# A change to a kernel

A Trainium2 kernel in Tile. Each change is traced through the code before it is run; then its result is given, and at the end why.

## The inputs

From the reference program:

~~~python
D_MODEL = 1024
BATCH = 1
SEQ = 256
DEPTH = 2
N_MEM = 256
HEAD_DIM = 64
N_MEM_HEADS = 4
MEM_WIDTH = N_MEM_HEADS * HEAD_DIM
CONV_WIDTH = D_MODEL - MEM_WIDTH
CONV_K = 3
N_Q_HEADS = CONV_WIDTH // HEAD_DIM
N_KV_HEADS = 4
GROUP = N_Q_HEADS // N_KV_HEADS
Q_WIDTH = N_Q_HEADS * HEAD_DIM
KV_WIDTH = N_KV_HEADS * HEAD_DIM
A_PROJ = 3 * CONV_WIDTH + MEM_WIDTH
B_PROJ = Q_WIDTH + MEM_WIDTH
WINDOW = 128
BLOCK = 128
REL_BUCKETS = 32
REL_MAX_DIST = 128
D_FF = ((8 * D_MODEL + 3 * 256 - 1) // (3 * 256)) * 256
N_A = DEPTH // 2
N_B = DEPTH - N_A
EPS = 1e-5
N_MIXERS = 2
N_ML_LAYERS = (DEPTH + 1) // 2
N_NSA_LAYERS = DEPTH // 2
RMS_EPS = 1e-6
LN_EPS = 1e-6
NEG_INF = -1e30
ML_INNER = 2 * D_MODEL
ML_HEADS = 4
ML_DH = ML_INNER // ML_HEADS
ML_CONV = 4
ML_QKV_BLK = 4
ML_NBLK = ML_INNER // ML_QKV_BLK
ML_CHUNK = 64
NSA_HEADS = 16
NSA_GROUPS = 4
NSA_HPG = NSA_HEADS // NSA_GROUPS
NSA_DK = 64
NSA_DV = 64
NSA_INNER = NSA_HEADS * NSA_DV
ROPE_DIM = NSA_DK // 4
def setup_inputs(seed=0):
    out = dict(first_inputs(seed))
    for name, value in second_inputs(seed + 1).items():
        if name != "x":
            out[name + "_2"] = value
    return out
def setup_inputs(seed=0):
    import zlib
    import numpy as np
    out = dict(_drawn_inputs(seed))
    spreads = {}
    factors = {'kv_norm': 3.934,
     'b_sinks': 6.75,
     'mem_norm': 7.967,
     'ml_conv_b_2': 3.077,
     'ml_ln_w_2': 5.395,
     'ml_skip_2': 8.0,
     'nsa_norm_2': 8.0,
     'nsa_b_gate_2': 8.0,
     'nsa_cmp_pe_2': 4.659,
     'final_norm_2': 2.957}
    for name, (base, spread) in spreads.items():
        noise = np.random.default_rng([zlib.crc32(name.encode()), seed]).standard_normal(out[name].shape)
        drawn = base * np.exp(spread * noise) if base else spread * noise
        out[name] = __import__('jax').numpy.asarray(drawn.astype(out[name].dtype))
    for name, factor in factors.items():
        out[name] = (out[name] * factor).astype(out[name].dtype)
    return out
~~~

## The kernel

This version passes the check below. Parts that the changes do not touch are left out, as marked.

~~~python
from contextlib import ExitStack
import numpy as np
import concourse.bass as bass
import concourse.tile as tile
from concourse import mybir
from concourse.masks import make_identity
from concourse._compat import with_exitstack
F32 = mybir.dt.float32
F32R = mybir.dt.float32r
AF = mybir.ActivationFunctionType
OP = mybir.AluOpType
AX = mybir.AxisListType
P = 128
S = 256
D = 1024
# ... lines 16 to 24 stand in the diff
    return out
def _phase_b(name, layer, nk, rows=None):
    rows = np.arange(nk * P) if rows is None else rows
    out = []
    for h in range(2):
        for i in range(nk // 2):
# ... lines 31 to 36 stand in the diff
    c = _blocks("a_w_in", 0, np.arange(1536, 2304))
    q = _blocks("a_w_in", 0, np.arange(2304, 2560))
# ... lines 39 to 54 left out
def _swa_blocks():
    k = _blocks("w_kv", None, np.arange(256))
    q = _blocks("b_w_q", 0, np.arange(768))
    m = _blocks("b_w_q", 0, np.arange(768, 1024))
# ... lines 59 to 67 stand in the diff
    return (3584 + 3 * h + b).reshape(-1)
def _nsa_blocks():
    def f(a, n):
        return _blocks("nsa_w_in_2", 0, np.arange(a, a + n))
    q, kc, vc = f(0, 1024), f(1024, 256), f(1280, 256)
    ks, kw, z = f(1536, 256), f(2048, 256), f(2560, 1024)
    gate = [("nsa_w_in_2", 0, _nsa_gate_cols())]
    first = kc + vc + ks + kw + gate
# ... lines 76 to 81 left out
def stream():
# ... lines 83 to 89 left out
    first, kk, rest = _swa_blocks()
    out += _phase_a(first[0])
    out += [("blk", b, 0) for b in kk[0]]
# ... lines 93 to 108 stand in the diff
    ws = np.zeros((len(specs), P, 1024), np.float32)
    def mat(name, layer):
        a = inputs[name]
        return a if layer is None else a[layer]
    for t, (kind, what, i) in enumerate(specs):
        if kind == "grp":
            v = ws[t].reshape(P, 2, 4, P)
            for b, (name, layer, cols) in enumerate(what):
                w = mat(name, layer)[256 * i:256 * i + 256][:, cols]
                v[:, :, b, :len(cols)] = w.reshape(2, P, len(cols)).transpose(1, 0, 2)
        elif kind == "blk":
            name, layer, cols = what
# ... lines 121 to 126 stand in the diff
            w = mat(name, layer)[rows][:, cols]
            v[:, :, :len(cols)] = w.reshape(2, P, len(cols)).transpose(1, 0, 2)
        else:
            v = ws[t].reshape(P, 2, 2, 256)
            w = inputs[what][:, 256 * i:256 * i + 256, 256:512]
            v[...] = w.reshape(2, 2, P, 256).transpose(2, 1, 0, 3)
    return ws
_SM = {}
# ... lines 135 to 141 stand in the diff
NSM = _n
def lay_small(inputs):
    sm = np.zeros((P, NSM), np.float32)
    def put(name, a):
        o, w = _SM[name]
        a = a.reshape(a.shape[0], -1)
        sm[:a.shape[0], o:o + w] = a
    def feat(v):
        return v.reshape(-1, P).T
    put("mem_norm", feat(inputs["mem_norm"]))
    for l in range(2):
        put("mix%d" % l, feat(inputs["norm_mix"][l]))
        put("ffn%d" % l, feat(inputs["norm_ffn"][l]))
    put("kvn", feat(inputs["kv_norm"]))
    put("fin", feat(inputs["final_norm"]))
# ... lines 157 to 167 stand in the diff
    wif = inputs["ml_w_if_2"][0].reshape(3, 4, P, 4, 8)
    put("wif", wif.transpose(2, 0, 1, 3, 4))
    put("sinks", np.broadcast_to(inputs["b_sinks"][0], (P, 12)))
# ... lines 171 to 201 left out
def kernel_body(ctx, tc, ws, xn, xT0, memn, memT0, small, band, rope, gfin, gfin2,
# ... lines 203 to 207 left out
    def dbg(name, ap):
        if dump is not None and name in dump:
            nc.sync.dma_start(dump[name], ap)
# ... lines 211 to 219 stand in the diff
    def acc(name="acc"):
        return bank("acc", name, 4)
    def trb(name="trb"):
        return bank("tr", name, 2)
    def att(name="att"):
        return bank("att", name, 2)
    def chunk(name, dt=F32):
        return cp.tile([P, 260], dt, tag="c", name=name)[:, :S]
    def col(name, w=1):
        return sm.tile([P, w], F32, tag="s%d" % w, name=name)
    def load_w():
        t = cur[0]
        cur[0] += 1
        raw = wp.tile([P, 1024], F32, tag="raw", name="raw")
        nc.sync.dma_start(raw, ws[t])
        hi = wp.tile([P, 1024], F32R, tag="hi", name="hi")
        lo = wp.tile([P, 1024], F32R, tag="lo", name="lo")
        nc.scalar.activation(hi, raw, AF.Copy)
        nc.vector.tensor_tensor(lo, raw, hi, op=OP.subtract)
        return specs[t][0], hi, lo
    smt = const.tile([P, NSM], F32, name="smt")
    def sv(name, i=0, n=1, rows=P):
        o = _SM[name][0]
        return smt[:rows, o + i:o + i + n]
# ... lines 244 to 247 left out
    ident = const.tile([P, P], F32, name="ident")
    make_identity(nc, ident)
    def split(src, name, gain=None):
        hi = chunk(name + "h", F32R)
        lo = chunk(name + "l", F32R)
# ... lines 253 to 260 left out
        hi = big.tile([P, 8, S], F32R, tag="xth", name="xth", bufs=2)
        lo = big.tile([P, 8, S], F32R, tag="xtl", name="xtl", bufs=2)
# ... lines 263 to 270 left out
    def transpose_x(src, tt, half, todo):
        pt = trb("xtp")
        for c in range(4):
            kc = 4 * half + c
            nc.tensor.transpose(pt[:, c * P:(c + 1) * P], src[:, kc * P:(kc + 1) * P], ident)
        for pair, gain in todo:
            for c in range(4):
                kc = 4 * half + c
                split_into(pair[0][:, kc, tt * P:(tt + 1) * P], pair[1][:, kc, tt * P:(tt + 1) * P],
                           pt[:, c * P:(c + 1) * P], gain[:, kc:kc + 1])
    def sumsq(src, half, ss, scale=1.0):
# ... lines 282 to 284 left out
    def rsq(ss, eps):
        v = col("var")
        nc.vector.tensor_tensor(v, ss[:, 0:1], ss[:, 1:2], op=OP.add)
        nc.vector.tensor_scalar(v, v, 1.0 / D, eps, op0=OP.mult, op1=OP.add)
        s = col("std")
# ... lines 290 to 295 stand in the diff
        for tt in range(2):
            nc.tensor.transpose(pt[:, tt * P:(tt + 1) * P], cols2[tt].to_broadcast([P, P]), ident)
        rb = wk.tile([P, S], F32, tag="rb", name="rb", bufs=2)
        nc.scalar.activation(rb, pt[:, :S], AF.Copy)
        rb8 = None
        if scale8:
            rb8 = wk.tile([P, S], F32, tag="rb8", name="rb8", bufs=2)
            nc.scalar.activation(rb8, pt[:, :S], AF.Copy, scale=0.125)
        return rb, rb8
    def mm3(o, lh, ll, rh, rl, start, stop):
# ... lines 306 to 311 stand in the diff
            kind, hi, lo = load_w()
            assert kind == "grp"
            for k2 in range(2):
                kc = 2 * i + k2
# ... lines 316 to 322 left out
    def proj_blk(pair, kinds, evac):
        for kd in kinds:
            kind, hi, lo = load_w()
            assert kind == "blk"
            a = acc()
            for kc in range(8):
# ... lines 329 to 334 stand in the diff
        for i in range(ntile):
            tiles.append(load_w())
        def one(i, tt):
            _, hi, lo = tiles[i]
            for k2 in range(2):
                kc = 2 * i + k2
                lh, ll = lhs(kc)
                o = k2 * 512
                s = slice(tt * P, tt * P + P)
                nc.tensor.matmul(accs[tt][:, :n], lh[:, s], hi[:, o:o + n], start=kc == 0, stop=False)
                nc.tensor.matmul(accs[tt][:, :n], lh[:, s], lo[:, o:o + n], start=False, stop=False)
                nc.tensor.matmul(accs[tt][:, :n], ll[:, s], hi[:, o:o + n], start=False,
                                 stop=kc == 2 * ntile - 1)
# ... lines 348 to 353 stand in the diff
            evac(tt, accs[tt][:, :n])
    x = [big.tile([P, D], F32, tag="x%d" % tt, name="x%d" % tt) for tt in range(2)]
    def residual(lhs, ntile, after):
        for h in range(2):
            def ev(tt, p, h=h):
                xs = x[tt][:, 512 * h:512 * h + 512]
# ... lines 360 to 365 stand in the diff
            self.pair = xt_pair()
            self.todo = [(self.pair, gain)]
            if gain2 is not None:
# ... lines 369 to 391 left out
    for kc in range(8):
# ... lines 393 to 395 left out
    for tt in range(2):
# ... lines 397 to 401 left out
    mrb, _ = bcast_row(mr)
# ... lines 403 to 406 left out
        for hh in range(2):
# ... lines 408 to 412 left out
    accs = [acc() for _ in range(4)]
    for i in range(4):
        _, hi, lo = load_w()
# ... lines 416 to 429 left out
    for tt in range(2):
# ... lines 431 to 434 left out
    for kc in range(8):
        split_into(nm0.pair[0][:, kc], nm0.pair[1][:, kc], xti[:, kc], sv("mix0", kc))
    for tt in range(2):
# ... lines 438 to 441 left out
    def softmax_tail(pr, sums, extra=None):
        rs = col("rs", 2)
# ... lines 444 to 455 stand in the diff
            for hh in range(2):
# ... lines 457 to 471 stand in the diff
            lg = pl.rearrange("p (h k) -> p h k", h=2)
            nc.vector.tensor_reduce(mx, lg, axis=AX.X, op=OP.max, negate=True)
            for hh in range(2):
# ... lines 475 to 481 stand in the diff
                v = MV[kb, l][:, (2 * b + hh) * 64:(2 * b + hh) * 64 + 64]
                nc.tensor.matmul(po[64 * hh:64 * hh + 64, :S], v, pts[kb][:, hh], start=kb == 0, stop=kb == 1)
        yT[6 + b] = split(po[:, :S], "ym")
    yT = [None] * 8
    tmp = {}
    def ev_a(kd, p):
        k, i = kd
# ... lines 489 to 495 stand in the diff
            nc.gpsimd.tensor_tensor(c, c, nm0.rb, op=OP.mult)
            tmp["c"] = c
        elif k == "u":
# ... lines 499 to 501 left out
            w = [sv("aconv", tap * 6 + i) for tap in range(3)]
            nc.scalar.activation(cv, v, AF.Copy, scale=w[2])
            nc.vector.scalar_tensor_tensor(cv[:, 1:], v[:, :S - 1], w[1], cv[:, 1:], op0=OP.mult, op1=OP.add)
# ... lines 505 to 517 stand in the diff
            k, i = kd
            t = chunk("ff")
            nc.vector.tensor_tensor(t, p, nm.rb, op=OP.mult)
# ... lines 521 to 529 left out
    nm = Norm(sv("ffn0", 0, 8), 1e-5)
# ... lines 531 to 540 left out
    y1 = [None] * 8
    def ev_b(kd, p):
# ... lines 543 to 550 left out
                nc.vector.tensor_tensor(KO[g][64:128], p[s], nm1.rb[s], op=OP.mult)
            return
# ... lines 553 to 579 stand in the diff
            for hh in range(2):
                h = 2 * i + hh
                nc.vector.tensor_tensor_reduce(pr[hh], lg[:, hh], bandt[h][:, S - n:], -1.0,
                                               nsink[:, h:h + 1], OP.add, OP.min, mx[:, hh:hh + 1])
                nc.scalar.activation(pr[hh], pr[hh], AF.Exp, scale=-1.0, bias=mx[:, hh:hh + 1],
                                     accum_out=sums[:, hh:hh + 1])
            es = col("es", 2)
            nc.vector.tensor_tensor(es, mx, sv("sinks", 2 * i, 2), op=OP.add)
# ... lines 588 to 601 stand in the diff
        b = chunk("band")
        nc.sync.dma_start(b, band[:, h])
        bandt.append(b)
    gft = big.tile([P, D], F32, tag="gf", name="gft", bufs=1)
    nc.sync.dma_start(gft, gfin.to_broadcast([P, D]))
    first, kk, rest = _swa_blocks()
    proj_a(nm1.pair, first[1], ev_b)
    proj_blk(nm1.pair2, kk[1], ev_b)
    def ev_v(tt, p):
# ... lines 611 to 620 stand in the diff
    nml = Norm(gml, 1e-5, final=True)
    ffn(1, nm, nml)
# ... lines 623 to 649 stand in the diff
    nc.gpsimd.memset(ones4, 1.0)
    mskT = const.tile([P, S], F32, name="mskT")
    nc.gpsimd.memset(mskT, 0.0)
    nc.gpsimd.affine_select(out=mskT[:, 0:P], in_=mskT[:, 0:P], compare_op=OP.is_ge, fill=NEG, base=0,
                            pattern=[[1, P]], channel_multiplier=-1)
    mskN = const.tile([P, S], F32, name="mskN")
    nc.gpsimd.memset(mskN, 0.0)
    nc.gpsimd.affine_select(out=mskN[:, P:S], in_=mskN[:, P:S], compare_op=OP.is_ge, fill=NEG, base=0,
                            pattern=[[-1, P]], channel_multiplier=1)
    xin = [None] * 16
    xc = [None] * 16
# ... lines 661 to 695 stand in the diff
            a = chunk("xin")
            nc.vector.tensor_tensor(a, p, nml.rb, op=OP.mult)
            cv = chunk("xc")
            w = [sv("mconv", tap * 16 + c) for tap in range(4)]
            nc.scalar.activation(cv, a, AF.Copy, scale=w[3])
            for d in range(1, 4):
                nc.vector.scalar_tensor_tensor(cv[:, d:], a[:, :S - d], w[3 - d], cv[:, d:],
                                               op0=OP.mult, op1=OP.add)
# ... lines 704 to 723 stand in the diff
        rt = chunk("rt")
        nc.gpsimd.memset(rt, 0.0)
        row = [chunk("row")[0:4] for i in range(5)]
        ip, xf, e, lf, bc = row
        nc.vector.tensor_scalar(ip, pr[0:4, 0:S], sv("bi", rows=4), None, op0=OP.add)
        nc.vector.tensor_scalar(xf, pr[0:4, S:2 * S], sv("bf", rows=4), None, op0=OP.add)
        nc.vector.scalar_tensor_tensor(e, xf, -1.0, xf, op0=OP.mult, op1=OP.max)
        nc.scalar.activation(e, e, AF.Exp, scale=-1.0)
        nc.vector.tensor_scalar(e, e, 1.0, None, op0=OP.add)
        nc.scalar.activation(lf, e, AF.Ln)
        nc.vector.scalar_tensor_tensor(lf, xf, 0.0, lf, op0=OP.min, op1=OP.subtract)
        nc.vector.tensor_tensor_scan(bc, ones4, lf, 0.0, OP.mult, OP.add)
        nc.vector.tensor_tensor(rt[0:4], ip, bc, op=OP.subtract)
        nc.vector.tensor_tensor_scan(e, rt[0:4], rt[0:4], 0.0, OP.max, OP.max)
# ... lines 738 to 743 stand in the diff
        nc.scalar.activation(RC, pt[:, :S].rearrange("p (t c) -> p t c", t=2), AF.Copy)
    yml = [None] * 16
    def ml_score(t):
        pm = trb("mb")
        for tt in range(2):
            nc.tensor.transpose(pm[:, tt * P:(tt + 1) * P],
                                RC[:, tt, 32 + t:33 + t].to_broadcast([P, P]), ident)
        w0 = chunk("w0")
        w1 = chunk("w1")
        nc.vector.tensor_tensor(w0, pm[:, 0:S], mskT, op=OP.add)
# ... lines 754 to 759 stand in the diff
        for c in range(4):
            nc.tensor.matmul(pq[:, S:S + P], kt[4 * t + c][:, P:S], xc[4 * t + c][:, P:S],
                             start=c == 0, stop=c == 3)
# ... lines 763 to 768 stand in the diff
            for h, n in enumerate((257, 256)):
                nc.tensor.matmul(pn[h][:, :n], w0[:, tt * P:(tt + 1) * P], vnat[0, t, h][:, :n],
# ... lines 771 to 778 left out
            rd = col("rd")
# ... lines 780 to 785 left out
            nc.vector.tensor_scalar(v, v, 1e-6, None, op0=OP.add)
            nc.scalar.activation(v, v, AF.Sqrt)
            nc.vector.reciprocal(v, v)
            nc.vector.tensor_tensor(rd, rd, v, op=OP.mult)
            nb = col("nb")
            nc.vector.tensor_scalar(nb, mv[:, 0:1], rd, -1.0, op0=OP.mult, op1=OP.mult)
            hn[tt] = wk.tile([P, 512], F32, tag="hn", name="hn", bufs=2)
# ... lines 793 to 798 stand in the diff
                for tt in range(2):
                    o = ii * S + tt * P
                    i = 2 * hp + ii
                    nc.tensor.transpose(pt[:, o:o + P], hn[tt][:, i * P:(i + 1) * P], ident)
            for ii in range(2):
                c = 4 * t + 2 * hp + ii
                y = chunk("yml")
                nc.scalar.activation(y, pt[:, ii * S:(ii + 1) * S], AF.Copy, scale=sv("mlw", c))
# ... lines 807 to 815 stand in the diff
        w1t.append([])
# ... lines 817 to 826 left out
    nc.gpsimd.affine_select(out=cmask, in_=cmask, compare_op=OP.is_ge, fill=NEG, base=-31,
                            pattern=[[P, 2], [-16, 16]], channel_multiplier=1)
    valid = const.tile([P, 1], F32, name="valid")
    nc.gpsimd.memset(valid, 1.0)
    nc.gpsimd.affine_select(out=valid, in_=valid, compare_op=OP.is_ge, fill=0.0, base=-31,
                            pattern=[[1, 1]], channel_multiplier=1)
# ... lines 833 to 838 left out
    for br in ("ks", "kw"):
# ... lines 840 to 856 left out
    yn = [None] * 8
    ptc = [None] * 4
    def rope_to(q, outs):
# ... lines 860 to 864 left out
        for o, s in outs:
            nc.vector.tensor_tensor(o, a[s], sh[s], op=OP.add)
# ... lines 867 to 891 stand in the diff
        nc.scalar.activation(KCM[0:64, :, 0], kv4, AF.Copy)
        nc.scalar.activation(KCM[64:128, :, 1], kv4, AF.Copy)
        pv = att("vcmp")
# ... lines 895 to 899 left out
        for g in range(4):
            for hh in range(4):
                nc.scalar.activation(VCM[g][32 * hh:32 * hh + 16, hh * 64:hh * 64 + 64],
                                     pv[32 * hh:32 * hh + 16, g * 64:g * 64 + 64], AF.Copy)
    def cmp_group(g):
        pl = att("clg")
        for tt in range(2):
            for pp in range(2):
                o = tt * 64 + pp * 32
                nc.tensor.matmul(pl[:, o:o + 32], qn[2 * g + pp][:, tt * P:(tt + 1) * P],
                                 KCM[:, g].rearrange("p h c -> p (h c)"), start=True, stop=True)
        sc = wk.tile([P, 2, 4, 16], F32, tag="csc", name="csc", bufs=2)
        nc.vector.tensor_tensor(sc, pl[:, 0:P].rearrange("p (t h c) -> p t h c", t=2, h=4),
                                cmask.unsqueeze(2).to_broadcast([P, 2, 4, 16]), op=OP.add)
        mx = sm.tile([P, 2, 4], F32, tag="cmx", name="cmx")
        nc.vector.tensor_reduce(mx, sc, axis=AX.X, op=OP.max)
        nc.vector.tensor_tensor(sc, sc, mx.unsqueeze(3).to_broadcast([P, 2, 4, 16]), op=OP.subtract)
        nc.scalar.activation(sc, sc, AF.Exp)
        su = sm.tile([P, 2, 4], F32, tag="csu", name="csu")
        nc.vector.tensor_reduce(su, sc, axis=AX.X, op=OP.add)
        nc.vector.reciprocal(su, su)
        nc.vector.tensor_tensor(su, su, gate[:, :, 4 * g:4 * g + 4], op=OP.mult)
# ... lines 922 to 927 stand in the diff
        ptc[g] = chunk("ptc")
# ... lines 929 to 941 stand in the diff
                for hh in range(2):
                    nc.vector.tensor_tensor_reduce(pr[hh], lg[:, hh], mskN[:, S - n:], -1.0, -NEG,
# ... lines 944 to 947 left out
                nc.vector.reciprocal(rs, sums)
                h0 = 16 * (1 + b) + 2 * i
# ... lines 950 to 963 stand in the diff
        yn[i] = split(y, "yn")
    def ev_n(kd, p):
        k, i = kd
        rb = nmn.rb
        if k in ("kc", "vc"):
            for g in (2 * i, 2 * i + 1):
                s = slice(64 * (g % 2), 64 * (g % 2) + 64)
# ... lines 971 to 977 stand in the diff
            outs = []
# ... lines 979 to 982 left out
        elif k == "g":
# ... lines 984 to 986 left out
            pt = trb("gtp")
# ... lines 988 to 997 left out
        else:
            szn[i] = chunk("szn")
# ... lines 1000 to 1008 stand in the diff
        for b in range(2):
# ... lines 1010 to 1016 left out
    def last(tt, h):
        sumsq(x[tt], h, fss[tt])
        if h == 1:
            r = rsq(fss[tt], 1e-6)
            for hh in range(2):
                xs = x[tt][:, 512 * hh:512 * hh + 512]
# ... lines 1023 to 1029 stand in the diff
    def tr(a):
        return np.ascontiguousarray(a[0].T.reshape(8, P, S).transpose(1, 0, 2))
# ... lines 1032 to 1046 left out
def kernel(**inputs):
# ... lines 1048 to 1052 left out
    for name, a in lay_inputs(inputs).items():
        arrays["in_%s_dram" % name] = a
        args.append(nc.dram_tensor("in_%s_dram" % name, a.shape, mybir.dt.from_np(a.dtype),
# ... lines 1056 to 1061 left out
~~~

## The check

Each version is built for the chip and then run in the instruction-level simulator with its race detector on. The run must end, and the outputs must be finite and agree with the reference within bounds. A version can fail by a data race, a semaphore race, a deadlock, NaN or inf, wrong values, a read of memory that it has not written, or a refusal by the build. The simulator fills memory that was never written with NaN and refuses most reads of bytes that still belong to an earlier tile. Tile gives a tile its slot at its first write; tiles of one tag take their slots in the order in which the code first writes them, while other ready work may be reordered; a deadlock over slots is found when the kernel is built. The race detector takes semaphore waits and drains, with what follows from them, as order. Queue order serves between TensorE's matmuls and transposes, except in the row-tile case below; on another engine it does not order a compute instruction's write after an earlier compute instruction's read, whatever the distance. It also counts as data races, when nothing orders them, two engines on one PSUM bank and 32-partition quadrant, reads included; two matmuls from different row tiles of one tiling mode into one bank and quadrant; and two Pool instructions in which different Q7 cores both read or both write the same 16 partitions, the cores being counted from each operand's start partition. A wait on an engine's compute instruction covers its earlier compute instructions. Most reads of SBUF or PSUM bytes last written under another tensor's name are refused, padding included.

## Change 1, to the kernel above

~~~diff
--- before.py
+++ after.py
@@ -16,9 +16,6 @@
 NEG = -1.0e30
 def _blocks(name, layer, cols):
     return [(name, layer, np.asarray(cols[i:i + P])) for i in range(0, len(cols), P)]
-def _ml_perm():
-    t, j, n = np.meshgrid(np.arange(4), np.arange(4), np.arange(128), indexing="ij")
-    return (512 * t + 4 * n + j).reshape(-1)
 def _phase_a(blocks):
     out = [("grp", blocks[:4], i) for i in range(4)]
     out += [("blk", b, 0) for b in blocks[4:]]
@@ -31,6 +28,9 @@
             out.append(("row", (name, layer, rows[i * 256:(i + 1) * 256],
                                 np.arange(512 * h, 512 * h + 512)), i))
     return out
+OUT_ORDER = [6, 7, 0, 1, 2, 3, 4, 5]
+def _phase_k(name, order):
+    return [("rowk", (name, 0, k), 0) for k in order]
 def _a_in_blocks():
     u = _blocks("a_w_in", 0, np.arange(0, 768))
     b = _blocks("a_w_in", 0, np.arange(768, 1536))
@@ -59,9 +59,8 @@
     first = m + q[0:2], [("m", 0), ("m", 1), ("q", 0), ("q", 1)]
     return first, (k, [("k", 0), ("k", 1)]), (q[2:], [("q", i) for i in range(2, 6)])
 def _ml_blocks():
-    pm = _ml_perm()
-    x = _blocks("ml_w_in_2", 0, pm)
-    z = _blocks("ml_w_in_2", 0, 2048 + pm)
+    x = _blocks("ml_w_in_2", 0, np.arange(2048))
+    z = _blocks("ml_w_in_2", 0, np.arange(2048, 4096))
     return x + z, [("x", i) for i in range(16)] + [("z", i) for i in range(16)]
 def _nsa_gate_cols():
     h, b = np.meshgrid(np.arange(16), np.arange(3), indexing="xy")
@@ -93,16 +92,16 @@
     out += [("row", ("w_kv", None, np.arange(i * 256, i * 256 + 256), np.arange(256, 512)), i)
             for i in range(4)]
     out += [("blk", b, 0) for b in rest[0]]
-    out += _phase_b("b_w_out", 0, 8)
+    out += _phase_k("b_w_out", OUT_ORDER)
     out += _phase_a(_ffn_blocks(1)[0]) + _phase_b("w_down", 1, 22)
     out += _phase_a(_ml_blocks()[0])
-    out += _phase_b("ml_w_out_2", 0, 16, _ml_perm())
+    out += _phase_k("ml_w_out_2", range(16))
     first, rest = _nsa_blocks()
     out += _phase_a(first[0])
     vcols = np.concatenate([np.arange(1792, 2048), np.arange(2304, 2560)])
     out += [("row", ("nsa_w_in_2", 0, np.arange(i * 256, i * 256 + 256), vcols), i) for i in range(4)]
     out += [("blk", b, 0) for b in rest[0]]
-    out += _phase_b("nsa_w_out_2", 0, 8)
+    out += _phase_k("nsa_w_out_2", range(8))
     return out
 def lay_stream(inputs):
     specs = stream()
@@ -121,6 +120,9 @@
             v = ws[t].reshape(P, 8, P)
             w = mat(name, layer)[:, cols]
             v[:, :, :len(cols)] = w.reshape(8, P, len(cols)).transpose(1, 0, 2)
+        elif kind == "rowk":
+            name, layer, k = what
+            ws[t] = mat(name, layer)[k * P:(k + 1) * P]
         elif kind == "row":
             name, layer, rows, cols = what
             v = ws[t].reshape(P, 2, 512)
@@ -135,7 +137,7 @@
 _n = 0
 for _name, _w in (("mem_norm", 8), ("mix0", 8), ("mix1", 8), ("ffn0", 8), ("ffn1", 8), ("kvn", 8),
                   ("fin", 8), ("mln", 8), ("nsan", 8), ("aconv", 18), ("mconv", 64), ("mcb", 16),
-                  ("mlw", 16), ("mskip", 16), ("wq", 64), ("wk", 64), ("wv", 64), ("wif", 384),
+                  ("mlw", 16), ("mskip", 16), ("wq", 64), ("wk", 64), ("wv", 64), ("wvt", 64), ("wif", 384),
                   ("sinks", 12), ("bgate", 1), ("bi", 1), ("bf", 1), ("pe", 32)):
     _SM[_name] = (_n, _w)
     _n += _w
@@ -157,11 +159,12 @@
     put("mln", feat(inputs["ml_norm_2"][0]))
     put("nsan", feat(inputs["nsa_norm_2"][0]))
     put("aconv", inputs["a_conv_w"][0].reshape(3, 6, P).transpose(2, 0, 1))
-    pm = _ml_perm()
-    put("mconv", inputs["ml_conv_w_2"][0][:, pm].reshape(4, 16, P).transpose(2, 0, 1))
-    put("mcb", feat(inputs["ml_conv_b_2"][0][pm]))
-    put("mlw", feat(inputs["ml_ln_w_2"][0][pm]))
-    put("mskip", feat(inputs["ml_skip_2"][0][pm]))
+    put("mconv", inputs["ml_conv_w_2"][0].reshape(4, 16, P).transpose(2, 0, 1))
+    put("mcb", feat(inputs["ml_conv_b_2"][0]))
+    put("mlw", feat(inputs["ml_ln_w_2"][0]))
+    put("mskip", feat(inputs["ml_skip_2"][0]))
+    wv = inputs["ml_w_v_2"][0].transpose(0, 2, 1).reshape(16, P, 4)
+    put("wvt", wv.transpose(1, 0, 2))
     for name in ("q", "k", "v"):
         w = inputs["ml_w_%s_2" % name][0].reshape(4, P, 4, 4)
         put("w" + name, w.transpose(1, 0, 2, 3))
@@ -211,9 +214,10 @@
     const = ctx.enter_context(tc.tile_pool(name="const", bufs=1))
     wp = ctx.enter_context(tc.tile_pool(name="wp", bufs=4))
     big = ctx.enter_context(tc.tile_pool(name="big", bufs=1))
-    cp = ctx.enter_context(tc.tile_pool(name="cp", bufs=66))
+    cp = ctx.enter_context(tc.tile_pool(name="cp", bufs=61))
     wk = ctx.enter_context(tc.tile_pool(name="wk", bufs=2))
     sm = ctx.enter_context(tc.tile_pool(name="sm", bufs=8))
+    dr = ctx.enter_context(tc.tile_pool(name="dr", bufs=1, space=bass.MemoryType.DRAM))
     ps = ctx.enter_context(tc.tile_pool(name="ps", bufs=1, space=bass.MemoryType.PSUM))
     def bank(tag, name, bufs):
         return ps.tile([P, 512], F32, tag=tag, name=name, bufs=bufs)
@@ -290,6 +294,9 @@
         nc.scalar.activation(s, v, AF.Sqrt)
         r = col("rst")
         nc.vector.reciprocal(r, s)
+        nc.vector.tensor_scalar(v, v, r, r, op0=OP.mult, op1=OP.mult)
+        nc.vector.tensor_scalar(v, v, -0.5, 1.5, op0=OP.mult, op1=OP.add)
+        nc.vector.tensor_tensor(r, r, v, op=OP.mult)
         return r
     def bcast_row(cols2, scale8=False):
         pt = trb("rbp")
@@ -306,6 +313,16 @@
         nc.tensor.matmul(o, lh, rh, start=start, stop=False)
         nc.tensor.matmul(o, lh, rl, start=False, stop=False)
         nc.tensor.matmul(o, ll, rh, start=False, stop=stop)
+    jobs = []
+    def tick(width=3):
+        for g in list(jobs[:width]):
+            try:
+                next(g)
+            except StopIteration:
+                jobs.remove(g)
+    def drain_to(done, width=3):
+        while not done():
+            tick(width)
     def proj_a(pair, kinds, evac):
         accs = [acc() for _ in range(4)]
         for i in range(4):
@@ -329,6 +346,7 @@
                 mm3(a[:, :S], hi[:, kc * P:kc * P + P], lo[:, kc * P:kc * P + P],
                     pair[0][:, kc], pair[1][:, kc], kc == 0, kc == 7)
             evac(kd, a[:, :S])
+            tick()
     def proj_nat(lhs, n, ntile, evac, tail):
         accs = [acc() for _ in range(2)]
         tiles = []
@@ -348,6 +366,7 @@
         for i in range(ntile - tail):
             for tt in range(2):
                 one(i, tt)
+            tick()
         for tt in range(2):
             for i in range(ntile - tail, ntile):
                 one(i, tt)
@@ -360,6 +379,35 @@
                 nc.vector.tensor_tensor(xs, p, xs, op=OP.add)
                 after(tt, h)
             proj_nat(lhs, 512, ntile, ev, min(2, ntile))
+    def residual_k(lhs, order, after, tail=2, width=3):
+        accs = [[acc() for _ in range(2)] for _ in range(2)]
+        late = []
+        n = len(order)
+        for m, kc in enumerate(order):
+            drain_to(lambda: lhs[kc] is not None, width)
+            kind, hi, lo = load_w()
+            assert kind == "rowk"
+            def one(tt, h, m=m, kc=kc, hi=hi, lo=lo):
+                s = slice(tt * P, tt * P + P)
+                c = slice(512 * h, 512 * h + 512)
+                o = accs[tt][h]
+                nc.tensor.matmul(o, lhs[kc][0][:, s], hi[:, c], start=m == 0, stop=False)
+                nc.tensor.matmul(o, lhs[kc][0][:, s], lo[:, c], start=False, stop=False)
+                nc.tensor.matmul(o, lhs[kc][1][:, s], hi[:, c], start=False, stop=m == n - 1)
+            if m < n - tail:
+                for tt in range(2):
+                    for h in range(2):
+                        one(tt, h)
+                tick(width)
+            else:
+                late.append(one)
+        for h in range(2):
+            for tt in range(2):
+                for one in late:
+                    one(tt, h)
+                xs = x[tt][:, 512 * h:512 * h + 512]
+                nc.vector.tensor_tensor(xs, accs[tt][h], xs, op=OP.add)
+                after(tt, h)
     class Norm:
         def __init__(self, gain, eps, scale8=False, gain2=None, final=False):
             self.eps, self.scale8, self.final = eps, scale8, final
@@ -444,12 +492,6 @@
         nc.vector.reciprocal(rs, sums)
         for hh in range(2):
             nc.vector.tensor_scalar(pr[hh], pr[hh], rs[:, hh:hh + 1], None, op0=OP.mult)
-    def probs(tt, n, name):
-        pl = att(name)
-        mx = col("mx", 2)
-        sums = col("sums", 2)
-        pr = [chunk("pr")[:, :n] for _ in range(2)]
-        return pl, mx, sums, pr
     def spread(pr, tt, nkb, pts):
         pt = trb("ptp")
         for kb in range(nkb):
@@ -457,15 +499,23 @@
                 o = (kb * 2 + hh) * P
                 nc.tensor.transpose(pt[:, o:o + P], pr[hh][:, kb * P:(kb + 1) * P], ident)
         for kb in range(nkb):
-            nc.scalar.activation(pts[kb][:, :, tt * P:(tt + 1) * P],
-                                 pt[:, kb * 256:kb * 256 + 256].rearrange("p (h q) -> p h q", h=2),
-                                 AF.Copy)
-    def pt_tiles():
-        return [wk.tile([P, 2, S], F32, tag="mpt%d" % kb, name="pts", bufs=2) for kb in range(2)]
+            src = pt[:, kb * 256:kb * 256 + 256].rearrange("p (h q) -> p h q", h=2)
+            dst = pts[kb]
+            if dst.shape[2] == S:
+                dst = dst[:, :, tt * P:(tt + 1) * P]
+            nc.scalar.activation(dst, src, AF.Copy)
+    def wide():
+        return wk.tile([P, 2, S], F32, tag="mpt", name="pts", bufs=6)
+    def narrow():
+        return chunk("ptn").rearrange("p (h q) -> p h q", h=2)
     def mem_attention(qT, l, b, yT):
-        pts = pt_tiles()
-        for tt in range(2):
-            pl, mx, sums, pr = probs(tt, S, "mlg")
+        pts = [wide(), wide()]
+        prs = []
+        for tt in range(2):
+            pl = att("mlg")
+            mx, sums = col("mx", 2), col("sums", 2)
+            pr = [chunk("pr") for _ in range(2)]
+            prs.append(pr)
             for hh in range(2):
                 nc.tensor.matmul(pl[:, hh * S:(hh + 1) * S], qT[:, tt * P:(tt + 1) * P], MK[l][b][hh],
                                  start=True, stop=True)
@@ -475,7 +525,10 @@
                 nc.scalar.activation(pr[hh], lg[:, hh], AF.Exp, bias=mx[:, hh:hh + 1],
                                      accum_out=sums[:, hh:hh + 1])
             softmax_tail(pr, sums)
-            spread(pr, tt, 2, pts)
+            yield
+        for tt in range(2):
+            spread(prs[tt], tt, 2, pts)
+            yield
         po = att("mpv")
         for kb in range(2):
             for hh in range(2):
@@ -489,7 +542,7 @@
         if k == "q":
             q = chunk("qm")
             nc.vector.tensor_tensor(q, p, nm0.rb8, op=OP.mult)
-            tmp["q", i] = q
+            jobs.append(mem_attention(q, 0, i, yT))
         elif k == "c":
             c = chunk("cc")
             nc.vector.tensor_tensor(c, p, nm0.rb, op=OP.mult)
@@ -505,13 +558,12 @@
             nc.vector.scalar_tensor_tensor(cv[:, 2:], v[:, :S - 2], w[0], cv[:, 2:], op0=OP.mult, op1=OP.add)
             nc.gpsimd.tensor_tensor(cv, cv, nm0.rb, op=OP.mult)
             tmp["cv"] = cv
-            if i in (2, 3):
-                mem_attention(tmp["q", i - 2], 0, i - 2, yT)
         else:
             y = chunk("yy")
             nc.vector.tensor_tensor(y, p, tmp["cv"], op=OP.mult)
             yT[i] = split(y, "yt")
     proj_a(nm0.pair, _a_in_blocks()[1], ev_a)
+    drain_to(lambda: not jobs)
     def ffn(l, nm, after):
         gT = []
         def ev(kd, p):
@@ -553,27 +605,24 @@
         q = chunk("qq")
         nc.vector.tensor_tensor(q, p, nm1.rb8, op=OP.mult)
         if k == "m":
-            tmp["q", i] = q
+            jobs.append(mem_attention(q, 1, i, y1))
         else:
             qs[i] = q
             if i > 1:
-                if i == 2:
-                    swa(0)
-                    swa(1)
-                if i == 4:
-                    mem_attention(tmp["q", 0], 1, 0, y1)
-                if i == 5:
-                    mem_attention(tmp["q", 1], 1, 1, y1)
-                swa(i)
+                jobs.append(swa(i))
     nsink = const.tile([P, 12], F32, name="nsink")
     nc.vector.tensor_scalar(nsink, sv("sinks", 0, 12), -1.0, None, op0=OP.mult)
     def swa(i):
-        pts = pt_tiles()
+        pts = [wide(), narrow()]
         g2 = [(2 * i + hh) // 3 for hh in range(2)]
+        prs = []
         for tt in range(2):
             n = P * (1 + tt)
-            pl, mx, sums, pr = probs(tt, n, "slg")
+            pl = att("slg")
             lg = pl.rearrange("p (h k) -> p h k", h=2)[:, :, :n]
+            mx, sums = col("mx", 2), col("sums", 2)
+            pr = [chunk("pr")[:, :n] for _ in range(2)]
+            prs.append(pr)
             for hh in range(2):
                 kk = (KE, KO)[hh][g2[hh]]
                 nc.tensor.matmul(lg[:, hh], qs[i][:, tt * P:(tt + 1) * P], kk[:, :n], start=True, stop=True)
@@ -588,14 +637,17 @@
             nc.scalar.activation(es, es, AF.Exp)
             nc.vector.tensor_tensor(sums, sums, es, op=OP.add)
             softmax_tail(pr, sums)
-            spread(pr, tt, 1 + tt, pts)
+            yield
+        for tt in range(2):
+            spread(prs[tt], tt, 1 + tt, pts)
+            yield
         po = att("spv")
         for hh in range(2):
             v = VN[0][:, g2[hh] * 64:g2[hh] * 64 + 64]
             nc.tensor.matmul(po[64 * hh:64 * hh + 64, :S], v, pts[0][:, hh], start=True, stop=False)
         for hh in range(2):
             v = VN[1][:, g2[hh] * 64:g2[hh] * 64 + 64]
-            nc.tensor.matmul(po[64 * hh:64 * hh + 64, P:S], v, pts[1][:, hh, P:S], start=False, stop=True)
+            nc.tensor.matmul(po[64 * hh:64 * hh + 64, P:S], v, pts[1][:, hh], start=False, stop=True)
         y1[i] = split(po[:, :S], "ys")
     bandt = []
     for h in range(12):
@@ -611,10 +663,11 @@
         VN[tt] = chunk("vn")
         nc.scalar.activation(VN[tt], p, AF.Copy, scale=nm1.r[tt])
     proj_nat(lambda kc: (nm1.pair2[0][:, kc], nm1.pair2[1][:, kc]), S, 4, ev_v, 0)
+    jobs.append(swa(0))
+    jobs.append(swa(1))
     proj_blk(nm1.pair, rest[1], ev_b)
     nm = Norm(sv("ffn1", 0, 8), 1e-5)
-    order = [6, 7, 0, 1, 2, 3, 4, 5]
-    residual(lambda kc: y1[kc], 4, nm)
+    residual_k(y1, OUT_ORDER, nm)
     dbg("x_mix1", x[0])
     gml = const.tile([P, 8], F32, name="gml")
     nc.vector.tensor_tensor(gml, sv("fin", 0, 8), sv("mln", 0, 8), op=OP.mult)
@@ -623,27 +676,50 @@
     dbg("x_b1", x[0])
     def w4(name):
         return sv(name, 0, 64).rearrange("p (t i j) -> p t i j", t=4, i=4)
-    def bc4(a, axis):
-        return a
     wif = sv("wif", 0, 384).rearrange("p (s t i g) -> p s t i g", s=3, t=4, i=4)
     AM = const.tile([P, 4, 4, 4], F32, name="am")
     t4 = const.tile([P, 4, 4, 4], F32, name="t4")
     for i in range(4):
-        a = w4("wq")[:, :, i, :].unsqueeze(3).to_broadcast([P, 4, 4, 4])
-        b = w4("wk")[:, :, i, :].unsqueeze(2).to_broadcast([P, 4, 4, 4])
+        a = w4("wk")[:, :, i, :].unsqueeze(3).to_broadcast([P, 4, 4, 4])
+        b = w4("wq")[:, :, i, :].unsqueeze(2).to_broadcast([P, 4, 4, 4])
         nc.gpsimd.tensor_tensor(AM if i == 0 else t4, a, b, op=OP.mult)
         if i:
             nc.gpsimd.tensor_tensor(AM, AM, t4, op=OP.add)
-    WF = [const.tile([P, 4, 4, 32], F32, name="wf%d" % s) for s in range(2)]
+    RA = const.tile([P, 16, 4], F32, name="ra")
+    dA = dr.tile([4, P, 16], F32, name="da")
+    nc.sync.dma_start(dA.rearrange("t n c -> n t c"), AM.rearrange("p t a b -> p t (a b)"))
+    nc.sync.dma_start(RA, dA.rearrange("t (k m) (j c) -> (m j) (t k) c", k=4, j=4))
+    WF = []
     t8 = const.tile([P, 4, 4, 8], F32, name="t8")
     for s, names in ((0, (("wq", 0), ("wk", 1))), (1, (("wv", 2),))):
-        nc.gpsimd.memset(WF[s], 0.0)
+        f = const.tile([P, 4, 4, 8], F32, name="f%d" % s)
+        first = True
         for name, src in names:
             for i in range(4):
                 a = w4(name)[:, :, i, :].unsqueeze(3).to_broadcast([P, 4, 4, 8])
                 b = wif[:, src, :, i, :].unsqueeze(2).to_broadcast([P, 4, 4, 8])
-                nc.gpsimd.tensor_tensor(t8, a, b, op=OP.mult)
-                nc.gpsimd.tensor_tensor(WF[s][:, :, :, 0:8], WF[s][:, :, :, 0:8], t8, op=OP.add)
+                nc.gpsimd.tensor_tensor(f if first else t8, a, b, op=OP.mult)
+                if not first:
+                    nc.gpsimd.tensor_tensor(f, f, t8, op=OP.add)
+                first = False
+        d = dr.tile([4, P, 32], F32, name="df%d" % s)
+        nc.sync.dma_start(d.rearrange("t n c -> n t c"), f.rearrange("p t j g -> p t (j g)"))
+        w = const.tile([P, 16, 32], F32, name="wf%d" % s)
+        nc.gpsimd.memset(w, 0.0)
+        nc.sync.dma_start(w[:, :, 0:8], d.rearrange("t (k m) (j g) -> (m j) (t k) g", k=4, j=4))
+        WF.append(w)
+    bmask = const.tile([P, 32], F32, name="bmask")
+    nc.gpsimd.memset(bmask, 1.0)
+    nc.gpsimd.affine_select(out=bmask, in_=bmask, compare_op=OP.is_ge, fill=0.0, base=0,
+                            pattern=[[-4, 32]], channel_multiplier=1)
+    nc.gpsimd.affine_select(out=bmask, in_=bmask, compare_op=OP.is_ge, fill=0.0, base=3,
+                            pattern=[[4, 32]], channel_multiplier=-1)
+    def blockdiag(r, c):
+        b = chunk("bd")[:, :P]
+        nc.gpsimd.tensor_tensor(b.rearrange("p (m j) -> p m j", j=4),
+                                bmask.unsqueeze(2).to_broadcast([P, 32, 4]),
+                                r[:, c:c + 1, :].to_broadcast([P, 32, 4]), op=OP.mult)
+        return b
     sel = const.tile([P, 32], F32, name="sel")
     nc.vector.tensor_reduce(sel, ident.rearrange("p (c r) -> p r c", c=4), axis=AX.X, op=OP.add)
     ones4 = const.tile([4, S], F32, name="ones4")
@@ -661,35 +737,39 @@
     kt = [None] * 16
     sz = [None] * 16
     vnat = {}
-    def mix4(dst, srcs, w):
-        nc.scalar.activation(dst, srcs[0], AF.Copy, scale=w[:, 0:1])
-        for j in range(1, 4):
-            nc.vector.scalar_tensor_tensor(dst, srcs[j], w[:, j:j + 1], dst, op0=OP.mult, op1=OP.add)
+    wvt = sv("wvt", 0, 64).rearrange("p (c i) -> p c i", c=16)
     def ml_head(t):
-        vts = []
-        for i in range(4):
-            v = chunk("vT")
-            mix4(v, xin[4 * t:4 * t + 4], w4("wv")[:, t, i, :])
-            vts.append(v)
-        for tt in range(2):
-            pt = trb("vtp")
-            for i in range(4):
-                nc.tensor.transpose(pt[:, i * P:(i + 1) * P], vts[i][:, tt * P:(tt + 1) * P], ident)
+        bds = [blockdiag(wvt, 4 * t + j) for j in range(4)]
+        bda = [blockdiag(RA, 4 * t + j) for j in range(4)]
+        for tt in range(2):
+            pv = att("pv")
+            for j in range(4):
+                nc.tensor.matmul(pv[:, j * P:(j + 1) * P], xin[4 * t + j][:, tt * P:(tt + 1) * P], bds[j],
+                                 start=True, stop=True)
             for h in range(2):
                 v = cp.tile([P, 260], F32, tag="c", name="vnat")
-                nc.scalar.activation(v[:, 0:256], pt[:, 256 * h:256 * h + 256], AF.Copy)
+                nc.scalar.activation(v[:, 0:256], pv[:, 256 * h:256 * h + 256], AF.Copy)
                 if h == 0:
                     nc.gpsimd.memset(v[:, 256:257], 1.0)
                 vnat[tt, t, h] = v
-        for j in range(4):
-            k = chunk("kt")
-            mix4(k, xc[4 * t:4 * t + 4], AM[:, t, j, :])
-            kt[4 * t + j] = k
+            yield
+        for jp in range(2):
+            pk = att("pk")
+            for j in (2 * jp, 2 * jp + 1):
+                c = 4 * t + j
+                o = (j % 2) * S
+                nc.tensor.matmul(pk[:, o:o + S], bda[j], xc[c], start=True, stop=True)
+                kt[c] = chunk("kt")
+                nc.scalar.activation(kt[c], pk[:, o:o + S], AF.Copy)
+            yield
         for s, src in ((0, xc), (1, xin)):
             for g in range(4):
-                nc.tensor.matmul(pg[32 * g:32 * g + 32, :S], WF[s][:, t, g, :], src[4 * t + g],
+                nc.tensor.matmul(pg[32 * g:32 * g + 32, :S], WF[s][:, 4 * t + g, :], src[4 * t + g],
                                  start=t == 0 and s == 0, stop=t == 3 and s == 1, tile_position=(0, 32 * g))
-    pg = att("gates")
+        if t == 3:
+            yield
+            yield from ml_gates()
+    pg = trb("gates")
     def ev_ml(kd, p):
         k, c = kd
         if k == "x":
@@ -704,20 +784,19 @@
             nc.scalar.activation(cv, cv, AF.Silu, bias=sv("mcb", c))
             xin[c], xc[c] = a, cv
             if c % 4 == 3:
-                ml_head(c // 4)
+                jobs.append(ml_head(c // 4))
         else:
             zt = chunk("zt")
             nc.vector.tensor_tensor(zt, p, nml.rb, op=OP.mult)
             nc.scalar.activation(zt, zt, AF.Silu)
             sz[c] = zt
-            if c == 0:
-                ml_gates()
             if c % 4 == 3:
-                ml_score(c // 4)
+                jobs.append(ml_score(c // 4))
     RC = const.tile([P, 2, P], F32, name="rc")
     def ml_gates():
         gs = chunk("gs")
         nc.vector.tensor_copy(gs, pg[:, :S])
+        yield
         pr = att("gsum")
         nc.tensor.matmul(pr[0:4, 0:S], sel[:, 0:4], gs, start=True, stop=True)
         nc.tensor.matmul(pr[0:4, S:2 * S], sel[:, 4:8], gs, start=True, stop=True)
@@ -738,6 +817,8 @@
         nc.vector.tensor_scalar(rt[32:36], e, -1.0, None, op0=OP.mult)
         nc.vector.tensor_tensor(xf, bc, e, op=OP.add)
         nc.scalar.activation(rt[64:68], xf, AF.Exp, scale=-1.0)
+        yield
+        yield
         pt = trb("rtp")
         for tt in range(2):
             nc.tensor.transpose(pt[:, tt * P:(tt + 1) * P], rt[:, tt * P:(tt + 1) * P], ident)
@@ -754,6 +835,7 @@
         nc.vector.tensor_tensor(w1[:, :P], pm[:, P:S], mskT[:, 0:P], op=OP.add)
         nc.scalar.activation(w0, w0, AF.Exp, bias=RC[:, 0, t:t + 1])
         nc.scalar.activation(w1[:, :P], w1[:, :P], AF.Exp, bias=RC[:, 1, t:t + 1])
+        yield
         pq = att("qk")
         for c in range(4):
             nc.tensor.matmul(pq[:, 0:S], kt[4 * t + c][:, 0:P], xc[4 * t + c], start=c == 0, stop=c == 3)
@@ -763,6 +845,7 @@
         sc = 512.0 ** -0.5
         nc.vector.scalar_tensor_tensor(w0, pq[:, 0:S], sc, w0, op0=OP.mult, op1=OP.mult)
         nc.vector.scalar_tensor_tensor(w1[:, :P], pq[:, S:S + P], sc, w1[:, :P], op0=OP.mult, op1=OP.mult)
+        yield
         hn = [None, None]
         for tt in range(2):
             pn = [att("num%d" % h) for h in range(2)]
@@ -793,6 +876,7 @@
             for h in range(2):
                 nc.scalar.activation(hn[tt][:, h * 256:h * 256 + 256], pn[h][:, :256], AF.Identity,
                                      scale=rd, bias=nb)
+            yield
         for hp in range(2):
             pt = trb("htp")
             for ii in range(2):
@@ -807,9 +891,10 @@
                 nc.vector.scalar_tensor_tensor(y, xc[c], sv("mskip", c), y, op0=OP.mult, op1=OP.add)
                 nc.gpsimd.tensor_tensor(y, y, sz[c], op=OP.mult)
                 yml[c] = split(y, "yl")
+            yield
     proj_a(nml.pair, _ml_blocks()[1], ev_ml)
     nmn = Norm(sv("nsan", 0, 8), 1e-6, scale8=True)
-    residual(lambda kc: yml[kc], 8, nmn)
+    residual_k(yml, range(16), nmn)
     dbg("x_ml", x[0])
     w1t = []
     for kv in range(2):
@@ -867,25 +952,29 @@
     def compress():
         hid = {}
         for kv, name in enumerate(("kc", "vc")):
-            X = [chunk("X") for _ in range(4)]
             ph = att("hid")
             for m4 in range(4):
-                Xv = X[m4].rearrange("p (m g c) -> p m g c", m=4, g=4)
+                X = chunk("X")
+                Xv = X.rearrange("p (m g c) -> p m g c", m=4, g=4)
                 nc.gpsimd.memset(Xv[:, :, :, 15:16], 0.0)
                 for mm in range(4):
                     m = 4 * m4 + mm
                     src = KC[name][:, :, 2 * m:2 * m + 225:16]
                     nc.vector.tensor_scalar(Xv[:, mm, :, 0:15], src, sv("pe", kv * 16 + m), None, op0=OP.add)
-                    nc.tensor.matmul(ph[0:64, 0:P], X[m4][:, mm * 64:mm * 64 + 64],
+                    nc.tensor.matmul(ph[0:64, 0:P], X[:, mm * 64:mm * 64 + 64],
                                      w1t[kv][m // 2][:, (m % 2) * P:(m % 2) * P + P],
                                      start=m == 0, stop=m == 15)
             h = wk.tile([64, P], F32, tag="hid", name="hid", bufs=2)
             nc.scalar.activation(h, ph[0:64, 0:P], AF.Silu)
+            hid[name] = h
+            yield
+        for name in ("kc", "vc"):
             pt = trb("hidT")
-            nc.tensor.transpose(pt[:, 0:64], h, ident[0:64, 0:64])
+            nc.tensor.transpose(pt[:, 0:64], hid[name], ident[0:64, 0:64])
             ht = wk.tile([P, 64], F32, tag="hidT", name="hidT", bufs=2)
             nc.scalar.activation(ht, pt[:, 0:64], AF.Copy)
             hid[name] = ht
+        yield
         pk = att("kcmp")
         nc.tensor.matmul(pk[0:64, 0:64], w2t[:, 0], hid["kc"], start=True, stop=True)
         kv4 = pk[0:64, 0:64].rearrange("p (g c) -> p g c", g=4)
@@ -922,6 +1011,8 @@
         pc = pcm[g % 2]
         nc.vector.tensor_tensor(pc[:, :, :, 0:16], sc, su.unsqueeze(3).to_broadcast([P, 2, 4, 16]),
                                 op=OP.mult)
+        yield
+        yield
         pt = trb("ctp")
         for tt in range(2):
             nc.tensor.transpose(pt[:, tt * P:(tt + 1) * P], pc[:, tt].rearrange("p h c -> p (h c)"), ident)
@@ -929,13 +1020,16 @@
         nc.scalar.activation(ptc[g], pt[:, :S], AF.Copy)
     def nsa_pair(i):
         g = i // 2
-        pts = {}
-        for b, br in enumerate(("ks", "kw")):
-            pts[b] = pt_tiles()
-            for tt in range(2):
-                n = P * (1 + tt)
-                pl, mx, sums, pr = probs(tt, n, "nlg")
+        pts = [[wide(), narrow()] for _ in range(2)]
+        prs = {}
+        for tt in range(2):
+            n = P * (1 + tt)
+            for b, br in enumerate(("ks", "kw")):
+                pl = att("nlg")
                 lg = pl.rearrange("p (h k) -> p h k", h=2)[:, :, :n]
+                mx, sums = col("mx", 2), col("sums", 2)
+                pr = [chunk("pr")[:, :n] for _ in range(2)]
+                prs[b, tt] = pr
                 for hh in range(2):
                     nc.tensor.matmul(lg[:, hh], qr[i][:, tt * P:(tt + 1) * P], KEO[br, g][hh][:, :n],
                                      start=True, stop=True)
@@ -950,14 +1044,18 @@
                 nc.vector.tensor_tensor(rs, rs, gate[:, tt, h0:h0 + 2], op=OP.mult)
                 for hh in range(2):
                     nc.vector.tensor_scalar(pr[hh], pr[hh], rs[:, hh:hh + 1], None, op0=OP.mult)
-                spread(pr, tt, 1 + tt, pts[b])
+            yield
+        for tt in range(2):
+            for b in range(2):
+                spread(prs[b, tt], tt, 1 + tt, pts[b])
+            yield
         po = att("npv")
         nc.tensor.matmul(po[:, :S], VCM[g][:, (i % 2) * P:(i % 2) * P + P], ptc[g], start=True, stop=False)
         for b in range(2):
             for kb in range(2):
                 for hh in range(2):
                     v = VS[kb, b][:, g * 64:g * 64 + 64]
-                    nc.tensor.matmul(po[64 * hh:64 * hh + 64, kb * P:S], v, pts[b][kb][:, hh, kb * P:S],
+                    nc.tensor.matmul(po[64 * hh:64 * hh + 64, kb * P:S], v, pts[b][kb][:, hh],
                                      start=False, stop=(b == 1 and kb == 1))
         y = chunk("yn")
         nc.vector.tensor_tensor(y, po[:, :S], szn[i], op=OP.mult)
@@ -971,7 +1069,7 @@
                 nc.vector.tensor_tensor(KC[k][0:64, g], p[s], rb[s], op=OP.mult)
                 nc.vector.tensor_tensor(KC[k][64:128, g, 0:S - 1], p[s, 1:S], rb[s, 1:S], op=OP.mult)
             if k == "vc" and i == 1:
-                compress()
+                jobs.append(compress())
         elif k in ("ks", "kw"):
             a = chunk("kra")
             nc.vector.tensor_tensor(a, p, rb, op=OP.mult)
@@ -1000,9 +1098,9 @@
             nc.vector.tensor_tensor(szn[i], p, rb, op=OP.mult)
             nc.scalar.activation(szn[i], szn[i], AF.Silu)
             if i % 2:
-                cmp_group(i // 2)
-                nsa_pair(i - 1)
-                nsa_pair(i)
+                jobs.append(cmp_group(i // 2))
+                jobs.append(nsa_pair(i - 1))
+                jobs.append(nsa_pair(i))
     first, rest = _nsa_blocks()
     proj_a(nmn.pair, first[1], ev_n)
     def ev_vs(tt, p):
@@ -1023,7 +1121,7 @@
                 nc.vector.scalar_tensor_tensor(xs, xs, r, gf2[:, 512 * hh:512 * hh + 512],
                                                op0=OP.mult, op1=OP.mult)
             nc.sync.dma_start(out[tt * P:(tt + 1) * P], x[tt])
-    residual(lambda kc: yn[kc], 4, last)
+    residual_k(yn, range(8), last)
     assert cur[0] == len(specs)
 def lay_inputs(inputs):
     inputs = {k: np.asarray(v) for k, v in inputs.items()}
~~~

### Trace

1. Inventory, in diff order.
- `_ml_perm` is removed; `_ml_blocks`, mconv, mcb, mlw and mskip take natural channel order.
- `_phase_k`/`rowk` stream one [128, 1024] tile per kc for three output projections.
- `wvt` (64 columns) is added to small. cp goes from 66 to 61 bufs, and a DRAM pool `dr` is added.
- `rsq` gets a Newton step.
- `jobs`, `tick` and `drain_to` are added, with ticks in proj_blk and proj_nat. `residual_k` takes four acc banks.
- `probs` and `pt_tiles` go; `wide` (tag mpt, 6 bufs) and `narrow` (tag c) replace them. mem_attention, swa, compress, cmp_group and nsa_pair become generators.
- AM swaps wq/wk, then passes through DRAM to RA. WF passes through DRAM too. bmask and blockdiag are new.
- ml_head uses matmuls in att banks. pg moves to tag tr. ml_gates and ml_score become generators, run by ticks.

2. Stream order. `for k in order` emits 8, 16 and 8 tiles. residual_k calls `load_w` once per kc in the same order and asserts "rowk". `ws[t] = mat(name, layer)[k * P:(k + 1) * P]` is [128, 1024]. Agrees.

3. residual_k banks: two tt by two h gives 4 acc tiles, and acc has bufs=4. Each accumulates with `start=m == 0` in its own bank, so no group clears another's bits. The late tail keeps 2 hi/lo pairs of the pool's 4. No trouble there.

4. Newton step: v is var+eps and r is about v^-0.5. v becomes v·r², then 1.5−0.5·v, and r is multiplied by it. That is the correct refinement, and v has no later reader in the printed lines.

5. Are the DRAM layouts right? AM's [n, t, (j c)] is stored as dA[t, n, 16]. Reading with n = 32k+m gives partition 4m+j, block 4t+k, and c. The offset of (m j) is 16m+4j, one uniform step of 4, and (t k) is 2048t+512k, also uniform. In natural order channel 512t+128k+4m+j sits on partition 4m+j of block 4t+k. The indexing matches. WF has the same form, and its memset covers columns 8..31 before the DMA fills 0..7. In AM, j comes from wk and c from wq, so lhsT rows are key inputs and columns query inputs; kt against xc then gives q·k.

6. bmask: first condition p−4m ≥ 0, second 3+4m−p ≥ 0, which leaves p in 4m..4m+3. blockdiag is block diagonal as meant.

7. spread with narrow: for kb=1 the shape is [P, 2, 128], and it is written only at tt=1 (`range(nkb)` with nkb=1+tt). The wide tile for kb=0 is written at both tt. Every column later read is written: pts[1] covers exactly queries 128..255.

8. Do generators in the first layers read things too early? mem_attention reads q (made before the append) and MK/MV from the opening phase. swa(0) and swa(1) are appended after ev_v has made VN, and qs[0], qs[1] exist from proj_a. `drain_to(lambda: not jobs)` fills yT before its use, and residual_k drains for each `lhs[kc]`. Closed by those lines.

9. The ML phase by hand. The lines of proj_a after its groups are left out, but blocks after the first four must take the "blk" stream tiles through proj_blk, which does `evac(kd, a[:, :S])` and then `tick()`. When ev_ml gets x15 it runs `jobs.append(ml_head(c // 4))` for head 3. Earlier heads need five `next` calls each: two tt yields, two jp yields, then the end. Head 2 starts at x11 and ends at x15, so there is no backlog.

10. Head 3, one call per block:
- x15: tt=0
- z0: tt=1
- z1: jp=0
- z2: jp=1
- z3: WF matmuls into pg, then `if t == 3: yield`
- z4: `nc.vector.tensor_copy(gs, pg[:, :S])`, yield
- z5: pr, scans and rt, then the first of two yields
- z6: the second yield
- z7: `pt = trb("rtp")`, transposes, and the write `nc.scalar.activation(RC, ...)`.

11. When does ml_score(0) start? ev_ml at z3 has `if c % 4 == 3`, so it appends ml_score(0) before proj_blk's tick. jobs is then [head3, score0]. The tick walks `list(jobs[:width])` with width 3, so both advance in that same tick. score0's first stretch has no yield before `RC[:, tt, 32 + t:33 + t].to_broadcast([P, P])` in two transposes, and then `bias=RC[:, 0, t:t + 1]`.

12. Is RC written anywhere before z3? `RC = const.tile([P, 2, P], F32, name="rc")` only creates it; no memset follows. Its only printed writer is the last line of ml_gates, reached at z7. The old code closed this with `if c == 0: ml_gates()` run straight through before `ml_score` at c=3; the diff removes that call. Dependencies follow the order of tracing, so a read traced at z3 cannot wait for a writer traced at z7. Backlog in heads could only make head 3 later, never score0 later than RC within width 3. So score0 reads a tile never written. score1 (appended at z7) is behind head3 in its tick and would be fine; only score0 is caught.

13. Could slots stop the build first? At z3, tr holds pg (freed after the z4 copy) and mb, which makes 2 of 2. At z5 the c tag holds about 44 (xc, kt, vnat after score0's pq) + 6 sz + rt + 5 rows + w0, w1 = 58 of 61. No cycle shows.

14. Space: cp loses 5·1056 = 5280 bytes; mpt gains 12288−8192 = 4096; wvt, RA, f0, f1 and bmask add 256+256+1024+128 = 1664. Net growth is 480 bytes; the total cannot be formed.

15. The NSA jobs keep list order. compress is appended at vc1, long before cmp_group(0) at z1 of that phase, and cmp_group runs ahead of the pairs. ptc is written at cmp_group's third call; nsa_pair needs it at its fifth, so it is in time.

16. Weighing. The RC read in score0 is certain on every schedule, since Python's own trace order sets it. It would appear as an unwritten-tile read, in the build or in the simulator; NaN in the weights would be only its consequence. No earlier fault was found. The forecast is a read of memory that was never written.

Verdict before the run: it reads memory that it has not written, or goes out of bounds (chance of passing: 5 in 100).

### Result

The version produced NaN or inf.

~~~text
NonfiniteError: mb_8000 has 32768 nan elements, 100%
~~~

## Trying a fix

Step 12 found this fault. `mb_8000` is score0's `pm = trb("mb")`, filled by transposing the unwritten RC. Its 32768 elements are 128 partitions times the 256 columns `pm[:, 0:S]`. RC must be written within head 3's last call, which precedes score0 in z3's tick.

~~~diff
--- before.py
+++ after.py
@@ -768,6 +768,5 @@
                                  start=t == 0 and s == 0, stop=t == 3 and s == 1, tile_position=(0, 32 * g))
         if t == 3:
-            yield
-            yield from ml_gates()
+            ml_gates()
     pg = trb("gates")
     def ev_ml(kd, p):
@@ -797,5 +796,4 @@
         gs = chunk("gs")
         nc.vector.tensor_copy(gs, pg[:, :S])
-        yield
         pr = att("gsum")
         nc.tensor.matmul(pr[0:4, 0:S], sel[:, 0:4], gs, start=True, stop=True)
@@ -818,6 +816,4 @@
         nc.vector.tensor_tensor(xf, bc, e, op=OP.add)
         nc.scalar.activation(rt[64:68], xf, AF.Exp, scale=-1.0)
-        yield
-        yield
         pt = trb("rtp")
         for tt in range(2):
~~~

In z3's tick head 3 comes first and traces all of `ml_gates()`, so RC has its writer before score0 reads it. All other calls keep their ticks: scores stay four ticks apart, and `hn` with two buffers is not shared. Delaying the scores instead would let score0 and score1 run in step and deadlock there. Tag c peaks near 52 + 6 = 58 of 61 by the printed lines. A later fault hidden by the NaN remains the main risk. Chance of passing: 84 in 100.

The patched version passed the check.

The pass confirms that head 3's call in z3's tick writes `RC` before score 0 reads it, and that the slots suffice; the patched version was not run on a chip. The patch cures the fault. It gives up four yields, so the gate chain, which change 1 spread over z4 to z7, is now traced whole at z3. The forecast that delayed scores would "deadlock there" was not tested: a delay that also keeps scores apart need not share `hn`. The three hunks were tested only together.

## Why change 1 failed

Tile takes dependencies from trace order, so a write traced at z7 cannot feed a read traced at z3; the check's NaN fill makes the missing order visible. Before the change, `ml_gates()` ran whole at `c == 0`, ahead of the first score at c = 3. A chip is harmed: the code would form the score weights of head 0 from leftover SBUF bytes.

The trace in hindsight. The cause was right, but the outcome forecast, a refused read of never-written memory, was not. Steps 11 and 12 decided it. Step 16 is false in "It would appear as an unwritten-tile read": the simulator let the read through and reported NaN, which the step had called "only its consequence". The recounts hold: z7 for `RC`, 58 of 61 slots, net 480 bytes. The result settles that the build found no slot deadlock, the doubt of step 13, and, since the version reached the simulator, that its memory fits, the total that step 14 could not form. Step 9 rested on left-out lines of `proj_a`. The failing run stopped in the ML phase and left step 15 open; the patched version passed with the NSA jobs unchanged, which bears it out.

To carry over. When straight calls become generators advanced by ticks, count the ticks to the writer of each shared tile and to its first reader. If the reader is traced first, no dependency on that writer exists, and a never-written tile can show up in this simulator as NaN in the reader's output.
